# A change to a kernel

A Trainium2 kernel in Tile for eight cores. Each change is traced through the code before it is run; then its result is given, and at the end why.

## The reference

~~~python
import jax, jax.numpy as jnp
from jax import lax
import numpy as np
D_MODEL = 1024
BATCH = 1
SEQ = 1024
DEPTH = 1
DEC_BATCH = 1
DEC_SEQ = 2048
PAST_LEN = 128
GRID_W = 64
N_MEM = 256
HEAD_DIM = 64
N_HEADS = 8
N_KV_HEADS = 2
ATTN_W = N_HEADS * HEAD_DIM
KV_W = N_KV_HEADS * HEAD_DIM
POOL_W = 256
POOL_WINDOWS = (2, 4, 8, 16)
POOL_GROUP = POOL_W // len(POOL_WINDOWS)
N_XHEADS = 4
XATTN_W = N_XHEADS * HEAD_DIM
MIX_W = POOL_W + ATTN_W + XATTN_W
IN_W = 2 * POOL_W + 2 * ATTN_W + 2 * KV_W + 2 * XATTN_W
Q_BLOCK = 128
ROPE_THETA = 10000.0
ROPE_PAIRS = HEAD_DIM // 4
EPS = 1e-6
kernel_name = "hybrid_pool_gqa_memory_encoder"
def rms_norm(x, g):
    xf = x.astype(jnp.float32)
    y = xf * lax.rsqrt(jnp.mean(xf * xf, axis=-1, keepdims=True) + EPS)
    return (y * g.astype(jnp.float32)).astype(x.dtype)
def axial_rope(T):
    rows = T // GRID_W
    row = jnp.repeat(jnp.arange(rows), GRID_W).astype(jnp.float32)
    col = jnp.tile(jnp.arange(GRID_W), rows).astype(jnp.float32)
    freqs = ROPE_THETA ** (-jnp.arange(ROPE_PAIRS, dtype=jnp.float32) / ROPE_PAIRS)
    ang = jnp.stack([row[:, None] * freqs, col[:, None] * freqs], axis=1)
    return jnp.cos(ang), jnp.sin(ang)
def apply_rope(x, cos, sin):
    B, T, H, D = x.shape
    xr = x.astype(jnp.float32).reshape(B, T, H, 2, 2, ROPE_PAIRS)
    a, b = xr[..., 0, :], xr[..., 1, :]
    c, s = cos[None, :, None], sin[None, :, None]
    out = jnp.stack([a * c - b * s, b * c + a * s], axis=-2)
    return out.reshape(B, T, H, D).astype(x.dtype)
def multiscale_pool(u, pool_w, pool_scale):
    B, T, _ = u.shape
    uf = u.astype(jnp.float32)
    cs = jnp.concatenate([jnp.zeros((B, 1, POOL_W), jnp.float32), jnp.cumsum(uf, axis=1)], axis=1)
    t = jnp.arange(T)
    outs = []
    for g, w in enumerate(POOL_WINDOWS):
        lo = jnp.clip(t - w // 2, 0, T)
        hi = jnp.clip(t + w - w // 2, 0, T)
        sl = slice(g * POOL_GROUP, (g + 1) * POOL_GROUP)
        csg = cs[:, :, sl]
        cnt = (hi - lo).astype(jnp.float32)[None, :, None]
        mean = (jnp.take(csg, hi, axis=1) - jnp.take(csg, lo, axis=1)) / cnt
        d = (mean - uf[:, :, sl]).astype(u.dtype)
        outs.append(jnp.einsum('btc,cd->btd', d, pool_w[g]))
    return jnp.concatenate(outs, axis=-1) * pool_scale
def block_self_attention(q, k, v):
    B, T, H, D = q.shape
    G = H // N_KV_HEADS
    nb = T // Q_BLOCK
    qb = q.reshape(B, nb, Q_BLOCK, N_KV_HEADS, G, D).transpose(1, 0, 2, 3, 4, 5)
    scale = D ** -0.5
    def one_block(qblk):
        s = jnp.einsum('bqkgd,bskd->bkgqs', qblk, k, preferred_element_type=jnp.float32) * scale
        p = jax.nn.softmax(s, axis=-1)
        return jnp.einsum('bkgqs,bskd->bqkgd', p.astype(v.dtype), v)
    o = lax.map(one_block, qb)
    return o.transpose(1, 0, 2, 3, 4, 5).reshape(B, T, H * D)
def memory_attention(q, k, v):
    B, T, XH, D = q.shape
    s = jnp.einsum('bthd,bmhd->bhtm', q, k, preferred_element_type=jnp.float32) * (D ** -0.5)
    p = jax.nn.softmax(s, axis=-1)
    return jnp.einsum('bhtm,bmhd->bthd', p.astype(v.dtype), v).reshape(B, T, XH * D)
SPLITS = [int(i) for i in np.cumsum([POOL_W, POOL_W, ATTN_W, KV_W, KV_W, ATTN_W, XATTN_W])]
def hybrid_layer(x, mem, cos, sin, norm_pre, norm_post, w_in, pool_w, pool_scale,
                 q_norm, k_norm, mem_norm, w_mem_kv, w_out):
    B, T, _ = x.shape
    h = rms_norm(x, norm_pre)
    z = jnp.einsum('btd,de->bte', h, w_in)
    u_pool, g_pool, q, k, v, g_attn, q_x, g_x = jnp.split(z, SPLITS, axis=-1)
    pool_out = multiscale_pool(u_pool, pool_w, pool_scale) * jax.nn.silu(g_pool)
    q = apply_rope(rms_norm(q.reshape(B, T, N_HEADS, HEAD_DIM), q_norm), cos, sin)
    k = apply_rope(rms_norm(k.reshape(B, T, N_KV_HEADS, HEAD_DIM), k_norm), cos, sin)
    v = v.reshape(B, T, N_KV_HEADS, HEAD_DIM)
    attn_out = block_self_attention(q, k, v) * jax.nn.silu(g_attn)
    mh = rms_norm(mem, mem_norm)
    kv_m = jnp.einsum('bmd,de->bme', mh, w_mem_kv)
    k_m, v_m = jnp.split(kv_m, [XATTN_W], axis=-1)
    M = mem.shape[1]
    x_out = memory_attention(q_x.reshape(B, T, N_XHEADS, HEAD_DIM),
                             k_m.reshape(B, M, N_XHEADS, HEAD_DIM),
                             v_m.reshape(B, M, N_XHEADS, HEAD_DIM)) * jax.nn.silu(g_x)
    mix = jnp.concatenate([pool_out, attn_out, x_out], axis=-1)
    y = jnp.einsum('bte,ed->btd', mix, w_out)
    return x + rms_norm(y, norm_post)
def run_trunk(x, mem, norm_pre, norm_post, w_in, pool_w, pool_scale,
              q_norm, k_norm, mem_norm, w_mem_kv, w_out):
    cos, sin = axial_rope(x.shape[1])
    for l in range(DEPTH):
        x = hybrid_layer(x, mem, cos, sin, norm_pre[l], norm_post[l], w_in[l], pool_w[l], pool_scale[l],
                         q_norm[l], k_norm[l], mem_norm[l], w_mem_kv[l], w_out[l])
    return x
def setup_float32(seed: int = 0) -> dict:
    key = jax.random.key(0)
    ks = jax.random.split(key, 16)
    f32 = jnp.float32
    def gain(k, shape):
        return 1.0 + 0.02 * jax.random.normal(k, shape, f32)
    return {
        "x_prompt": jax.random.normal(ks[0], (BATCH, SEQ, D_MODEL), f32),
        "x_sample": jax.random.normal(ks[1], (DEC_BATCH, DEC_SEQ, D_MODEL), f32),
        "mem_prompt": jax.random.normal(ks[2], (BATCH, N_MEM, D_MODEL), f32),
        "mem_sample": jax.random.normal(ks[3], (DEC_BATCH, N_MEM, D_MODEL), f32),
        "norm_pre": gain(ks[4], (DEPTH, D_MODEL)),
        "norm_post": gain(ks[5], (DEPTH, D_MODEL)),
        "w_in": jax.random.normal(ks[6], (DEPTH, D_MODEL, IN_W), f32) * D_MODEL ** -0.5,
        "pool_w": jax.random.normal(ks[7], (DEPTH, len(POOL_WINDOWS), POOL_GROUP, POOL_GROUP), f32) * POOL_GROUP ** -0.5,
        "pool_scale": 1.0 + 0.1 * jax.random.normal(ks[8], (DEPTH, POOL_W), f32),
        "q_norm": gain(ks[9], (DEPTH, HEAD_DIM)),
        "k_norm": gain(ks[10], (DEPTH, HEAD_DIM)),
        "mem_norm": gain(ks[11], (DEPTH, D_MODEL)),
        "w_mem_kv": jax.random.normal(ks[12], (DEPTH, D_MODEL, 2 * XATTN_W), f32) * D_MODEL ** -0.5,
        "w_out": jax.random.normal(ks[13], (DEPTH, MIX_W, D_MODEL), f32) * MIX_W ** -0.5,
    }
def reference_float32(x_prompt, x_sample, mem_prompt, mem_sample, norm_pre, norm_post, w_in, pool_w, pool_scale,
              q_norm, k_norm, mem_norm, w_mem_kv, w_out):
    y_prompt = run_trunk(x_prompt, mem_prompt, norm_pre, norm_post, w_in, pool_w, pool_scale,
                         q_norm, k_norm, mem_norm, w_mem_kv, w_out)
    y_sample = run_trunk(x_sample, mem_sample, norm_pre, norm_post, w_in, pool_w, pool_scale,
                         q_norm, k_norm, mem_norm, w_mem_kv, w_out)
    return (y_prompt, y_sample)
_drawn_inputs = setup_float32
def setup_float32(seed=0):
    import zlib
    import numpy as np
    out = dict(_drawn_inputs(seed))
    spreads = {}
    factors = {'norm_pre': 2.757, 'norm_post': 3.824, 'q_norm': 8.0, 'k_norm': 8.0, 'mem_norm': 8.0}
    for name, (base, spread) in spreads.items():
        noise = np.random.default_rng([zlib.crc32(name.encode()), seed]).standard_normal(out[name].shape)
        drawn = base * np.exp(spread * noise) if base else spread * noise
        out[name] = __import__('jax').numpy.asarray(drawn.astype(out[name].dtype))
    for name, factor in factors.items():
        out[name] = (out[name] * factor).astype(out[name].dtype)
    return out
def setup_inputs():
    return {k: jnp.asarray(v).astype(jnp.bfloat16) for k, v in setup_float32(0).items()}
def reference(**inputs):
    out = reference_float32(**{k: v.astype(jnp.float32) for k, v in inputs.items()})
    return jax.tree.map(lambda v: v.astype(jnp.bfloat16), out)
~~~

## The kernel

This version passes the check below.

~~~python
import numpy as np
import concourse.bass as bass
from concourse import mybir
from concourse.libnrt import get_dma_mask_from_physical, logical_to_physical_core_id, physical_to_logical_core_id
F32 = mybir.dt.float32
F16 = mybir.dt.float16
BF16 = mybir.dt.bfloat16
AF = mybir.ActivationFunctionType
OP = mybir.AluOpType
AX = mybir.AxisListType
GROUPS = [list(range(8))]
EPS = 1e-6
def input_shard_spec():
    ax = ("core_a", "core_b", "hbm")
    return {
        "mem_prompt": (None, ax, None),
        "mem_sample": (None, ax, None),
    }
def rope_tables():
    freqs = 10000.0 ** (-np.arange(16, dtype=np.float64) / 16)
    tab = np.zeros((8, 128, 3, 2, 64), np.float32)
    p = np.arange(128)
    for c in range(8):
        for j, t in enumerate((256 * c + p, 256 * c + 128 + p, 128 * c + p)):
            row = (t // 64)[:, None] * freqs
            col = (t % 64)[:, None] * freqs
            tab[c, :, j, 0] = np.concatenate([np.cos(row), np.cos(row), np.cos(col), np.cos(col)], 1)
            tab[c, :, j, 1] = np.concatenate([-np.sin(row), np.sin(row), -np.sin(col), np.sin(col)], 1)
    return tab.reshape(8, 128, 384)
def edge_tables():
    tab = np.ones((8, 128, 2, 5, 8), np.float32)
    for c in range(8):
        for half in range(2):
            for hi in range(2):
                w = (2, 4, 8, 16)[2 * half + hi]
                for e, (T, t0) in enumerate(((2048, 256 * c), (2048, 256 * c + 248), (1024, 128 * c), (1024, 128 * c + 120))):
                    t = t0 + np.arange(8)
                    cnt = np.clip(t + w // 2, 0, T) - np.clip(t - w // 2, 0, T)
                    tab[c, hi * 64:hi * 64 + 64, half, e] = w / cnt
                tab[c, hi * 64:hi * 64 + 64, half, 4] = 1.0 / w
    return tab.reshape(8, 128, 80)
def halo_masks():
    m = np.ones((8, 96, 1), np.float32)
    m[0, 64:72] = 0
    m[0, 80:88] = 0
    m[7, 72:80] = 0
    m[7, 88:96] = 0
    return m
U0, GP0, Q0, K0, GA0, QX0, GX0 = 0, 256, 512, 1024, 1280, 1792, 2048
TC = (8, 136, 280)
KP, VP, KM, VMEM = 0, 256, 388, 516
NT = 416
def mates(arm):
    node, phys = divmod(arm, 128)
    logical = physical_to_logical_core_id(phys, node)
    return [node * 128 + logical_to_physical_core_id(logical - logical % 8 + r, node, trn_type="TRN2") for r in range(8)]
def routes(arm):
    m = mates(arm)
    assert all(k // 8 == arm // 8 for k in m)
    return m.index(arm), m[0] % 128, get_dma_mask_from_physical(arm % 128, m[0] % 128)
def kernel(tc, ins, outs):
    nc = tc.nc
    xp, xs = ins["x_prompt"], ins["x_sample"]
    rope_d = nc.inline_tensor(rope_tables(), name="rope_tab")
    edge_d = nc.inline_tensor(edge_tables(), name="edge_tab")
    mask_d = nc.inline_tensor(halo_masks(), name="halo_mask")
    ident_d = nc.inline_tensor(np.eye(128, dtype=np.float16), name="ident_tab")
    from contextlib import ExitStack
    from itertools import chain
    es = ExitStack()
    with es:
        st = es.enter_context(tc.sbuf_pool(name="st", bufs=1))
        wk = es.enter_context(tc.sbuf_pool(name="wk", bufs=2))
        wk1 = es.enter_context(tc.sbuf_pool(name="wk1", bufs=1))
        pp = es.enter_context(tc.sbuf_pool(name="pp", bufs=6))
        wpool = tc.sbuf_pool(name="wpool", bufs=1)
        wp = wpool.__enter__()
        psA = es.enter_context(tc.psum_pool(name="psA", bufs=2))
        psB = es.enter_context(tc.psum_pool(name="psB", bufs=2))
        psC = es.enter_context(tc.psum_pool(name="psC", bufs=2))
        psD = es.enter_context(tc.psum_pool(name="psD", bufs=2))
        x_t = [st.tile([128, 1024], BF16, name=f"x{j}") for j in range(3)]
        x3 = st.tile([96, 1024], BF16, name="x3")
        ident = st.tile([128, 128], F16, name="ident")
        g18 = st.tile([18, 128], BF16, name="g18")
        nrm_qk = st.tile([128, 2, 64], BF16, name="nrm_qk")
        nc.scalar.dma_start(out=ident[:], in_=ident_d[:, :])
        nc.scalar.dma_start(out=g18[0:8, :], in_=ins["norm_pre"][0].rearrange("(a p) -> a p", p=128))
        nc.scalar.dma_start(out=g18[8:16, :], in_=ins["mem_norm"][0].rearrange("(a p) -> a p", p=128))
        nc.scalar.dma_start(out=g18[16:18, :], in_=ins["pool_scale"][0].rearrange("(a p) -> a p", p=128))
        nc.scalar.dma_start(out=nrm_qk[:, 1, :], in_=ins["k_norm"][0:1, :].broadcast_to([128, 64]))
        nc.scalar.dma_start(out=nrm_qk[:, 0, :], in_=ins["q_norm"][0:1, :].broadcast_to([128, 64]))
        pid = nc.sync.partition_id()
        nc.sync.dma_start(out=x_t[0][:], in_=xs[0, bass.ds(pid * 256, 128), :])
        nc.sync.dma_start(out=x_t[1][:], in_=xs[0, bass.ds(pid * 256 + 128, 128), :])
        w_in = wp.tile([128, 8, 2304], BF16, name="w_in")
        w_in_d = ins["w_in"][0].rearrange("(kt p) n -> p kt n", p=128)
        def load_w(c0, n):
            return nc.sync.dma_start(out=w_in[:, :, c0:c0 + n], in_=w_in_d[:, :, c0:c0 + n])
        load_w(K0, 256)
        rope = st.tile([128, 3, 2, 64], F32, name="rope")
        nc.sync.dma_start(out=rope[:].rearrange("p a b c -> p (a b c)"), in_=rope_d[bass.ds(pid, 1), :, :].rearrange("a p f -> (a p) f"))
        load_w(Q0, 512)
        load_w(GA0, 512)
        nc.sync.dma_start(out=x_t[2][:], in_=xp[0, bass.ds(pid * 128, 128), :])
        nc.sync.dma_start(out=x3[0:32, :], in_=ins["mem_prompt"][0])
        nc.sync.dma_start(out=x3[32:64, :], in_=ins["mem_sample"][0])
        nc.sync.dma_start(out=x3[64:72, :], in_=xp[0, bass.ds((pid * 128 + 1016) % 1024, 8), :])
        nc.sync.dma_start(out=x3[72:80, :], in_=xp[0, bass.ds((pid * 128 + 128) % 1024, 8), :])
        nc.sync.dma_start(out=x3[80:88, :], in_=xs[0, bass.ds((pid * 256 + 2040) % 2048, 8), :])
        nc.sync.dma_start(out=x3[88:96, :], in_=xs[0, bass.ds((pid * 256 + 256) % 2048, 8), :])
        mask = st.tile([96, 1], F32, name="mask")
        nc.sync.dma_start(out=mask[:], in_=mask_d[bass.ds(pid, 1), :, :].rearrange("a p f -> (a p) f"))
        w_mem = wp.tile([128, 8, 512], BF16, name="w_mem")
        pw = st.tile([128, 2, 128], BF16, name="pw")
        edge = st.tile([128, 2, 5, 8], F32, name="edge")
        w_out = st.tile([128, 8, 1024], BF16, name="w_out")
        gpost = st.tile([128, 1024], BF16, name="gpost")
        def order(later, earlier):
            tc.add_manual_dep(later.ins, earlier.ins.name, mybir.DependencyInfo(mybir.DependencyClass.NoSync, mybir.DependencyReason.DATA), reason="order")
        mark = {}
        def behind(send, *dmas):
            for dma in dmas:
                tc.add_manual_dep(dma.ins, send.ins.name, mybir.DependencyInfo(mybir.DependencyClass.Sync, mybir.DependencyReason.DATA), reason="send first")
        def loads2(send):
            load_x = load_w(QX0, 512)
            load_mem = nc.sync.dma_start(out=w_mem[:], in_=ins["w_mem_kv"][0].rearrange("(kt p) n -> p kt n", p=128))
            behind(send, load_x, load_mem, load_w(U0, 512))
        def loads3(send):
            pwd = ins["pool_w"][0].rearrange("(f b) c d -> b c f d", b=2)
            behind(
                send,
                nc.sync.dma_start(out=edge[:].rearrange("p a b c -> p (a b c)"), in_=edge_d[bass.ds(pid, 1), :, :].rearrange("a p f -> (a p) f")),
                *[nc.sync.dma_start(out=pw[b * 64:b * 64 + 64, :, b * 64:b * 64 + 64], in_=pwd[b]) for b in range(2)],
                nc.sync.dma_start(out=w_out[:], in_=ins["w_out"][0].rearrange("(kt p) n -> p kt n", p=128)),
                nc.sync.dma_start(out=gpost[:], in_=ins["norm_post"][0:1, :].broadcast_to([128, 1024])),
            )
        zero = st.tile([128, 512], F16, name="zero")
        nc.vector.memset(zero[:], 0.0)
        nhalf = st.tile([128, 16], F32, name="nhalf")
        nc.gpsimd.memset(nhalf[:], -0.5)
        warm = st.tile([128, 1], F32, name="warm")
        nc.gpsimd.memset(warm[:], 1.0)
        nc.gpsimd.tensor_tensor(warm[:], warm[:], nhalf[:, 0:1], OP.pow)
        nc.vector.memset(pw[:], 0.0)
        sS = st.tile([128, 512], F16, name="sS")
        sV = st.tile([128, 264], F16, name="sV")
        sP = st.tile([128, 772], F16, name="sP")
        nc.vector.memset(sS[:], 1.0)
        nc.vector.memset(sP[:, KP:VP], 1.0)
        nc.vector.memset(sP[:, VP:KM], 2.0)
        nc.vector.memset(sP[:, KM:772], 0.0)
        nc.vector.memset(sV[:], 2.0)
        GS = st.tile([128, 8, 512], F16, name="GS")
        GV = st.tile([128, 8, 264], F16, name="GV")
        GP = st.tile([128, 8, 772], F16, name="GP")
        QA = [st.tile([128, 4, 128], F16, name=f"QA{j}") for j in range(3)]
        QB = [st.tile([128, 4, 128], F16, name=f"QB{j}") for j in range(3)]
        for j in range(3):
            nc.vector.memset(QA[j][64:65, :, :], 0.0)
            nc.vector.memset(QB[j][0:64, :, :], 0.0)
        gT = st.tile([128, 18], F32, name="gT")
        fixed = tc.manual_schedule(engines={mybir.EngineType.PE, mybir.EngineType.Pool})
        fixed.__enter__()
        warmup = psC.tile([128, 512], F32, name="c")
        def keep_warm(n):
            for _ in range(n):
                nc.tensor.matmul(warmup[:], lhsT=zero[:, 0:128], rhs=zero[:], start=True, stop=True)
        keep_warm(9)
        ps = psC.tile([128, 512], F32, name="c")
        nc.tensor.matmul(ps[:, 0:18], lhsT=g18[:], rhs=ident[0:18, 0:18], start=True, stop=True)
        keep_warm(9)
        nc.vector.tensor_copy(gT[:], ps[:, 0:18])
        psch = st.tile([128, 2], F32, name="psch")
        nc.vector.tensor_scalar(psch[:], gT[:, 16:18], 0.5, None, OP.mult)
        swap = nrm_qk[:].rearrange("p a (x b i) -> p a x b i", x=2, b=2)
        tabs = [st.tile([128, 3, 2, 64], F32, name=f"tab{a}") for a in range(2)]
        hT = st.tile([128, 8, NT], F16, name="hT")
        memT = st.tile([128, 8, 64], F16, name="memT")
        def rstd_of(ssq, n, scale, rows=128, tag="rstd"):
            v = wk.tile([128, 16], F32, name="var_" + tag)
            var = nc.gpsimd.tensor_scalar(v[:rows, :n], ssq, scale, EPS, OP.mult, OP.add)
            if tag in mark:
                order(var, mark[tag])
            r = wk.tile([128, 16], F32, name=tag)
            mark["pow"] = nc.gpsimd.tensor_tensor(r[:rows, :n], v[:rows, :n], nhalf[:rows, :n], OP.pow)
            return r
        def prep(j):
            x, rows = (x_t[j], 128) if j < 3 else (x3, 96)
            junk = wk1.tile([128, 1024], BF16, name="junk")
            ssq = wk.tile([128, 1], F32, name="ssq")
            square = nc.scalar.activation(junk[:rows, :], x[:rows, :], AF.Square, accum_out=ssq[:rows, :])
            if j > 1:
                order(square, mark["sq"])
            yield
            r = rstd_of(ssq[:rows, :], 1, 1.0 / 1024, rows)
            if j == 3:
                nc.gpsimd.tensor_mul(r[:96, 0:1], r[:96, 0:1], mask[:])
            yield
            h = wk.tile([128, 1024], F16, name="h")
            scaled = nc.vector.tensor_scalar(h[:rows, :], x[:rows, :], r[:rows, 0:1], None, OP.mult)
            if j == 3:
                order(scaled, mark["h"])
            yield
            pt = psC.tile([128, 8, 128], F16, name="c")
            for kt in range(8):
                nc.tensor.transpose(pt[:, kt, 0:rows], h[:rows, kt * 128:kt * 128 + 128], ident[:rows, :rows])
            yield
            if j < 3:
                for kt in range(4, 8 * (j == 2)):
                    mark["sq"] = nc.scalar.mul(hT[:, kt, TC[j]:TC[j] + 128], pt[:, kt, :], gT[:, kt:kt + 1])
                for a in range(0, 4 if j == 2 else 8, 4):
                    mark["h"] = nc.vector.tensor_mul(hT[:, a:a + 4, TC[j]:TC[j] + 128], pt[:, a:a + 4, :], gT[:, a:a + 4].unsqueeze(2).broadcast_to([128, 4, 128]))
            else:
                nc.vector.tensor_mul(memT[:], pt[:, :, 0:64], gT[:, 8:16].unsqueeze(2).broadcast_to([128, 8, 64]))
                for src, dst in ((64, 272), (72, 408), (80, 0), (88, 264)):
                    nc.vector.tensor_mul(hT[:, :, dst:dst + 8], pt[:, :, src:src + 8], gT[:, 0:8].unsqueeze(2).broadcast_to([128, 8, 8]))
            yield
        def idle(n):
            for _ in range(n):
                yield
        def tok_mm(ps, j, c0, n):
            for kt in range(8):
                nc.tensor.matmul(ps, lhsT=hT[:, kt, TC[j]:TC[j] + 128], rhs=w_in[:, kt, c0:c0 + n], start=kt == 0, stop=kt == 7)
        def rope_apply(out, z, j, a, nh, eng):
            sq = wk.tile([128, nh * 64], F32, name="sq_%d" % a)
            nc.scalar.activation(sq[:, :nh * 64], z, AF.Square)
            yield
            ss = wk.tile([128, 16], F32, name=f"ss{a}")
            nc.vector.tensor_reduce(ss[:, :nh], sq[:, :nh * 64].rearrange("p (h d) -> p h d", d=64), AX.X, OP.add)
            r = rstd_of(ss[:, :nh], nh, 1.0 / 64, tag=f"rstd_h{a}")
            yield
            t1 = wk.tile([128, nh * 64], F32, name="t1_%d" % a)
            t2 = wk.tile([128, nh * 64], F32, name="t2_%d" % a)
            if eng is nc.gpsimd:
                zs = wk1.tile([128, 512], F32, name="zs")
                nc.scalar.copy(zs[:], z)
                z = zs[:]
            zv = z.rearrange("p (h d) -> p h d", d=64)
            z5 = z.rearrange("p (h x b i) -> p h x b i", x=2, b=2, i=16)
            t15 = t1[:, :nh * 64].rearrange("p (h d) -> p h d", d=64)
            t25 = t2[:, :nh * 64].rearrange("p (h x b i) -> p h x b i", x=2, b=2, i=16)
            C = tabs[a][:, j, 0, :].unsqueeze(1).broadcast_to([128, nh, 64])
            S = tabs[a][:, j, 1, :].rearrange("p (x b i) -> p x b i", x=2, b=2)
            first = eng.tensor_mul(t15, zv, C)
            if eng is nc.gpsimd:
                order(first, mark["pow"])
            yield
            for b in range(2):
                second = eng.tensor_mul(t25[:, :, :, b, :], z5[:, :, :, 1 - b, :],
                                        S[:, :, b, :].unsqueeze(1).broadcast_to([128, nh, 2, 16]))
                if eng is nc.gpsimd:
                    order(second, mark["pow"])
            yield
            eng.tensor_add(t1[:, :nh * 64], t1[:, :nh * 64], t2[:, :nh * 64])
            last = eng.tensor_mul(out, t15, r[:, :nh].unsqueeze(2).broadcast_to([128, nh, 64]))
            if eng is nc.gpsimd:
                mark["rstd_h0"] = last
            elif nh == 8:
                mark["q0"] = last
            yield
        def kv(j, pool, tag):
            ps = pool.tile([128, 512], F32, name=tag)
            tok_mm(ps[:, 0:256], j, K0, 256)
            kr = wk.tile([128, 128], F16, name="kr")
            yield
            yield from rope_apply(kr[:].rearrange("p (h d) -> p h d", d=64), ps[:, 0:128], j, 1, 2, nc.vector)
            yield from idle(1 if j < 2 else 4)
            if j < 2:
                vdst = sV[:, j * 132:j * 132 + 132]
                ka, kb = sS[0:64, j * 128:j * 128 + 128], sS[64:128, 256 + j * 128:256 + j * 128 + 128]
            else:
                vdst = sP[:, VP:VP + 132]
                ka, kb = sP[0:64, 0:128], sP[64:128, 128:256]
            pt = psC.tile([128, 128], F16, name="c")
            nc.tensor.transpose(pt[:], kr[:], ident[:])
            yield
            nc.vector.tensor_copy(ka, pt[0:64, :])
            moved = nc.scalar.copy(kb, pt[64:128, :])
            if j == 1:
                mark["sq"] = moved
            nc.scalar.copy(vdst.rearrange("p (h d) -> p h d", d=66)[:, :, 0:64], ps[:, 128:256].rearrange("p (h d) -> p h d", d=64))
            yield
        def memkv():
            ps = psC.tile([128, 512], F32, name="c")
            for f in range(2):
                for kt in range(8):
                    nc.tensor.matmul(ps[:, f * 64:f * 64 + 64], lhsT=w_mem[:, kt, f * 128:f * 128 + 128], rhs=memT[:, kt, :], start=kt == 0, stop=kt == 7)
                yield
            nc.scalar.copy(sP[:, KM:KM + 128], ps[:, 0:128])
            ps2 = psC.tile([128, 512], F32, name="c")
            for kt in range(8):
                nc.tensor.matmul(ps2[0:64, 0:256], lhsT=memT[:, kt, :], rhs=w_mem[:, kt, 256:512], start=kt == 0, stop=kt == 7)
            yield
            nc.scalar.copy(sP[0:64, VMEM:VMEM + 256], ps2[0:64, 0:256])
            yield
        def gather(dst, src, stream):
            with tc.collective(replica_groups=GROUPS, shared_outs=[dst[:]], sems=1, stream=stream) as cc:
                (recv,) = cc.sems
                inc = cc.remote_dma_broadcast_einops(dst[:], src[:], remote_sem=recv, repeat="R p f -> S p R f")
                cc.wait_inc(recv, inc, acquire=[dst[:]])
            return cc.last_trigger
        def qproj(j, pool, tag, eng):
            ps = pool.tile([128, 512], F32, name=tag)
            for kt in range(8):
                nc.tensor.matmul(ps[:], lhsT=hT[:, kt, TC[j]:TC[j] + 128], rhs=w_in[:, kt, Q0:Q0 + 512], start=kt == 0, stop=kt == 7)
                if kt % 2:
                    yield
            qr = wk.tile([128, 4, 2, 64], F16, name="qr")
            yield from rope_apply(qr[:].rearrange("p a b d -> p b a d"), ps[:], j, 0, 8, eng)
            yield from idle(6)
            pt = psA.tile([128, 4, 128], F16, name="a") if j == 0 else psC.tile([128, 4, 128], F16, name="c")
            for p in range(4):
                nc.tensor.transpose(pt[:, p, :], qr[:, p, :, :].rearrange("p b d -> p (b d)"), ident[:])
            yield
            nc.scalar.copy(QA[j][0:64, :, :], pt[0:64, :, :])
            (nc.vector.tensor_copy if j == 0 else nc.scalar.copy)(QB[j][64:128, :, :], pt[64:128, :, :])
            yield
        gate = [st.tile([128, 768], F16, name=f"gate{j}") for j in range(3)]
        def silu2(out, z, n, split=False):
            if split:
                t = wk.tile([128, 512], F16, name="tanh16")
                zs = wk.tile([128, 512], F16, name="z16")
                order(nc.scalar.activation(t[:, :n], z, AF.Tanh, scale=0.5), mark["sq"])
                nc.scalar.copy(zs[:, :n], z)
                yield
                nc.scalar.add(t[:, :n], t[:, :n], 1.0)
                yield
                order(nc.vector.tensor_mul(out, t[:, :n], zs[:, :n]), mark["h"])
            else:
                t = wk.tile([128, 512], F32, name="tanh")
                nc.scalar.activation(t[:, :n], z, AF.Tanh, scale=0.5)
                yield
                order(nc.vector.scalar_tensor_tensor(out, t[:, :n], 1.0, z, OP.add, OP.mult), mark["q0"])
        def gates(j, c0, n, o):
            ps = psC.tile([128, 512], F32, name="c")
            for kt in range(8):
                nc.tensor.matmul(ps[:, 0:n], lhsT=hT[:, kt, TC[j]:TC[j] + 128], rhs=w_in[:, kt, c0:c0 + n], start=kt == 0, stop=kt == 7)
                if kt % 2:
                    yield
            yield from silu2(gate[j][:, o:o + n], ps[:, 0:n], n, j > 0)
            yield
        QX = st.tile([128, 2, NT], F16, name="QX")
        def feat_mm(ps, c0):
            for kt in range(8):
                nc.tensor.matmul(ps[:, 0:NT], lhsT=w_in[:, kt, c0:c0 + 128], rhs=hT[:, kt, :], start=kt == 0, stop=kt == 7)
                if kt % 2:
                    yield
        def qx():
            for f in range(2):
                ps = psB.tile([128, 512], F32, name="b")
                yield from feat_mm(ps, QX0 + f * 128)
                nc.scalar.mul(QX[:, f, :], ps[:, 0:NT], 0.125)
                yield
        mixP = st.tile([128, 2, NT], F16, name="mixP")
        pools = {}
        def pool(f):
            ps = psC.tile([128, 512], F32, name="c")
            yield from feat_mm(ps, GP0 + f * 128)
            gp = wk.tile([128, NT], F16, name="gp")
            yield from silu2(gp[:], ps[:, 0:NT], NT)
            yield
            ps = psC.tile([128, 512], F32, name="c")
            yield from feat_mm(ps, U0 + f * 128)
            u = wk.tile([128, NT], F32, name="u")
            nc.scalar.copy(u[:], ps[:, 0:NT])
            yield
            s = wk.tile([128, NT], F32, name="s0")
            nc.gpsimd.tensor_add(s[:, 1:NT], u[:, 0:NT - 1], u[:, 1:NT])
            lo, hi = 1, NT
            if f == 0:
                s2 = wk.tile([128, NT], F32, name="s1")
                nc.gpsimd.tensor_add(s2[64:128, 2:NT - 1], s[64:128, 1:NT - 2], s[64:128, 3:NT])
                yield
                nc.gpsimd.tensor_copy(s[64:128, 2:NT - 1], s2[64:128, 2:NT - 1])
            else:
                s2 = wk.tile([128, NT], F32, name="s1")
                nc.gpsimd.tensor_add(s2[:, 2:NT - 1], s[:, 1:NT - 2], s[:, 3:NT])
                yield
                s = wk.tile([128, NT], F32, name="s0")
                nc.gpsimd.tensor_add(s[:, 4:NT - 3], s2[:, 2:NT - 5], s2[:, 6:NT - 1])
                s2 = wk.tile([128, NT], F32, name="s1")
                yield
                nc.gpsimd.tensor_add(s2[64:128, 8:NT - 8], s[64:128, 4:NT - 12], s[64:128, 12:NT - 4])
                nc.gpsimd.tensor_copy(s[64:128, 8:NT - 8], s2[64:128, 8:NT - 8])
            for e, c in enumerate((8, 256, 280, 400)):
                nc.gpsimd.tensor_mul(s[:, c:c + 8], s[:, c:c + 8], edge[:, f, e, :])
            yield
            d = wk.tile([128, NT], F16, name="d")
            nc.vector.scalar_tensor_tensor(d[:, 8:408], s[:, 8:408], edge[:, f, 4, 0:1], u[:, 8:408], OP.mult, OP.subtract)
            yield
            pools[f] = pool_out(f, d, gp)
        def pool_out(f, d, gp):
            ps = psC.tile([128, 512], F32, name="c")
            nc.tensor.matmul(ps[:, 8:408], lhsT=pw[:, f, :], rhs=d[:, 8:408], start=True, stop=True)
            yield
            nc.vector.scalar_tensor_tensor(mixP[:, f, 8:408], ps[:, 8:408], psch[:, f:f + 1], gp[:, 8:408], OP.mult, OP.mult)
            yield
        nk = (16, 16, 8)
        def keys(j, b, kt):
            if j < 2:
                r, i = kt // 2, kt % 2
                k = GS[0:65, r, i * 128:i * 128 + 128] if b == 0 else GS[:, r, 256 + i * 128:256 + i * 128 + 128]
                v = GV[:, r, i * 132 + b * 66:i * 132 + b * 66 + 65]
            else:
                k = GP[0:65, kt, 0:128] if b == 0 else GP[:, kt, 128:256]
                v = GP[:, kt, VP + b * 66:VP + b * 66 + 65]
            return k, v
        def keys4(j, b, c):
            if j < 2:
                return GS[0:65, 2 * c:2 * c + 2, 0:256] if b == 0 else GS[:, 2 * c:2 * c + 2, 256:512]
            return GP[0:65, 4 * c:4 * c + 4, 0:128] if b == 0 else GP[:, 4 * c:4 * c + 4, 128:256]
        def maxes():
            post = []
            for j in range(3):
                nch = nk[j] // 4
                for b in range(2):
                    Q = QA[j][0:65] if b == 0 else QB[j][:]
                    mx = wk.tile([128, 4, 4], F32, name="mx")
                    for h in range(4):
                        for c in range(nch):
                            if j + b == 0 and c % 2:
                                ps = psD.tile([128, 512], F32, name="d")
                            else:
                                ps = psA.tile([128, 512], F32, name="a")
                            nc.tensor.matmul(ps[:], lhsT=Q[:, h, :], rhs=keys4(j, b, c), start=True, stop=True)
                            top = nc.vector.reduce_max(mx[:, h, c:c + 1], ps[:], AX.X)
                            if j + b + h == 0 and c < 2:
                                order(top, mark["h"])
                            yield
                            if post:
                                next(post[0], None) or post.pop()
                    post.append(max_row(j, b, mx[:, :, 0:nch]))
            for _ in post[0]:
                yield
        def max_row(j, b, mx):
            mneg = wk.tile([128, 4], F16, name="mneg")
            nc.vector.tensor_reduce(mneg[:], mx, AX.X, OP.max, negate=True)
            for _ in range(2):
                yield True
            ps = psA.tile([128, 512], F32, name="a")
            for h in range(4):
                nc.tensor.matmul(ps[0:65, h * 128:h * 128 + 128], lhsT=mneg[:, h:h + 1].broadcast_to([128, 65]), rhs=ident[:], start=True, stop=True)
            if b == 0:
                nc.scalar.copy(QA[j][64:65, :, :].rearrange("p h q -> p (h q)"), ps[64:65, :])
            else:
                nc.scalar.copy(QB[j][0:1, :, :].rearrange("p h q -> p (h q)"), ps[0:1, :])
            rows.add((j, b))
            yield True
        mixT = [st.tile([128, 6, 128], F16, name=f"mixT{j}") for j in range(3)]
        def attend():
            todo = [(j, b, kt) for j in range(3) for b in range(2) for kt in range(nk[j])]
            ready, ends = [], []
            acc = None
            def scores(j, b, kt):
                assert (j, b) in rows
                Q = QA[j][0:65] if b == 0 else QB[j][:]
                ps = psB.tile([128, 512], F32, name="b")
                nc.tensor.matmul(ps[:], lhsT=keys(j, b, kt)[0], rhs=Q.rearrange("p h q -> p (h q)"), start=True, stop=True)
                P = pp.tile([128, 4, 128], F16, name="P")
                nc.scalar.activation(P[:].rearrange("p h q -> p (h q)"), ps[:], AF.Exp)
                ready.append(P)
            scores(*todo[0])
            scores(*todo[1])
            for i, (j, b, kt) in enumerate(todo):
                if kt == 0:
                    acc = psD.tile([128, 4, 65], F32, name="d")
                    nc.tensor.matmul(acc[:].rearrange("p h d -> p (h d)"), lhsT=zero[:, 0:128], rhs=zero[:, 0:260], start=True, stop=False, skip_group_check=True)
                if i + 2 < len(todo):
                    scores(*todo[i + 2])
                P = ready.pop(0)
                for h in range(4):
                    nc.tensor.matmul(acc[:, h, :], lhsT=P[:, h, :], rhs=keys(j, b, kt)[1], start=False, stop=kt == nk[j] - 1, skip_group_check=True)
                if ends:
                    next(ends[0], None) or ends.pop()
                if kt == nk[j] - 1:
                    ends.append(finish(j, b, acc))
                yield
            for _ in ends[0]:
                yield
        done = set()
        rows = set()
        def finish(j, b, acc):
            rs = wk.tile([128, 4], F32, name="rs")
            nc.vector.reciprocal(rs[:], acc[:, :, 64])
            mix = wk.tile([128, 4, 64], F16, name="mix")
            nc.vector.tensor_mul(mix[:], acc[:, :, 0:64], rs[:].unsqueeze(2).broadcast_to([128, 4, 64]))
            nc.vector.tensor_mul(mix[:], mix[:], gate[j][:, b * 256:b * 256 + 256].rearrange("p (h d) -> p h d", d=64))
            yield True
            pt = psD.tile([128, 2, 128], F16, name="d")
            for i in range(2):
                nc.tensor.transpose(pt[:, i, :], mix[:, 2 * i:2 * i + 2, :].rearrange("p h d -> p (h d)"), ident[:])
            nc.vector.tensor_copy(mixT[j][:, 2 * b:2 * b + 2, :], pt[:])
            done.add((j, b))
            yield True
        VM = st.tile([128, 2, 2, 256], F16, name="VM")
        def mem_values():
            for q in range(4):
                for s in range(2):
                    src = GP[32 * s:32 * s + 32, :, VMEM:VMEM + 256].rearrange("p (t q) f -> p t q f", q=4)[:, :, q, :]
                    nc.sync.dma_start(out=VM[32 * q:32 * q + 32, s, :, :], in_=src)
        def memattn(j):
            s = 1 if j < 2 else 0
            mneg = wk.tile([128, 4], F32, name="mnegx")
            l = wk.tile([128, 4], F32, name="l")
            P = wk1.tile([128, 4, 256], F16, name="Px")
            for h in range(4):
                f, o = h // 2, h % 2 * 64
                ps = psC.tile([128, 512], F32, name="c")
                nc.tensor.matmul(ps[:, 0:256], lhsT=QX[o:o + 64, f, TC[j]:TC[j] + 128],
                                 rhs=GP[o:o + 64, :, KM + f * 64 + s * 32:KM + f * 64 + s * 32 + 32], start=True, stop=True)
                nc.vector.tensor_reduce(mneg[:, h:h + 1], ps[:, 0:256], AX.X, OP.max, negate=True)
                nc.scalar.activation(P[:, h, :], ps[:, 0:256], AF.Exp, bias=mneg[:, h:h + 1], accum_out=l[:, h:h + 1])
                yield
            pt = psC.tile([128, 8, 128], F16, name="c")
            for h in range(4):
                for t in range(2):
                    nc.tensor.transpose(pt[:, 2 * h + t, :], P[:, h, t * 128:t * 128 + 128], ident[:])
            yield
            PT = wk1.tile([128, 8, 128], F16, name="PT")
            nc.vector.tensor_copy(PT[:], pt[:])
            yield
            acc = psC.tile([128, 4, 64], F32, name="c")
            for h in range(4):
                for t in range(2):
                    nc.tensor.matmul(acc[:, h, :], lhsT=PT[:, 2 * h + t, :], rhs=VM[:, s, t, h * 64:h * 64 + 64], start=t == 0, stop=t == 1)
            yield
            rs = wk.tile([128, 4], F32, name="rsx")
            nc.vector.reciprocal(rs[:], l[:])
            nc.vector.tensor_scalar(rs[:], rs[:], 0.5, None, OP.mult)
            yield
            mix = wk.tile([128, 4, 64], F16, name="mixx")
            nc.vector.tensor_mul(mix[:], acc[:], rs[:].unsqueeze(2).broadcast_to([128, 4, 64]))
            nc.vector.tensor_mul(mix[:], mix[:], gate[j][:, 512:768].rearrange("p (h d) -> p h d", d=64))
            yield
            pt = psC.tile([128, 2, 128], F16, name="c")
            for i in range(2):
                nc.tensor.transpose(pt[:, i, :], mix[:, 2 * i:2 * i + 2, :].rearrange("p h d -> p (h d)"), ident[:])
            nc.vector.tensor_copy(mixT[j][:, 4:6, :], pt[:])
            yield
        def to_rank0(dsts, srcs, stream):
            engines = [routes(k) for k in range(512)]
            with tc.collective(replica_groups=GROUPS, shared_outs=[d[:] for d in dsts], sems=len(dsts), stream=stream) as cc:
                for arm in tc.SwitchCoreId([mybir.EngineType.Pool]):
                    rank, home, mask = engines[int(arm)]
                    for recv, dst, src in zip(cc.sems, dsts, srcs):
                        cc.remote_dma_fused([bass.RemoteDMATransfer(
                            dma_engine_mask=mask, srcs=[src],
                            dsts=[bass.Dst(dst[:, rank, :], rid=arm.pa.rid, pnc=home % 8, write_sem=recv.sem)])])
                    if rank == 0:
                        for recv, dst in zip(cc.sems, dsts):
                            cc.wait_inc(recv, sum(bin(routes(m)[2]).count("1") for m in mates(int(arm))), acquire=[dst[:]])
        def outproj(j, pool, tag):
            ps = [pool.tile([128, 512], F32, name=tag) for _ in range(2)]
            order = (0, 1, 6, 7, 2, 3, 4, 5)
            def part(i, n):
                kt = order[i]
                lhsT = mixP[:, kt, TC[j]:TC[j] + 128] if kt < 2 else mixT[j][:, kt - 2, :]
                nc.tensor.matmul(ps[n][:], lhsT=lhsT, rhs=w_out[:, kt, n * 512:n * 512 + 512], start=i == 0, stop=i == 7)
            for i in range(6):
                part(i, 0)
                part(i, 1)
                yield
            ssq = wk.tile([128, 2], F32, name="ssqy")
            junk = wk1.tile([128, 1024], BF16, name="junk")
            for n in range(2):
                part(6, n)
                part(7, n)
                nc.scalar.activation(junk[:, 0:512], ps[n][:], AF.Square, accum_out=ssq[:, n:n + 1])
                yield
            v = wk.tile([128, 2], F32, name="var_y")
            nc.gpsimd.tensor_scalar(v[:, 0:1], ssq[:, 0:1], 1024 * EPS, None, OP.add)
            nc.gpsimd.tensor_scalar(v[:, 1:2], ssq[:, 1:2], v[:, 0:1], 1.0 / 1024, OP.add, OP.mult)
            r = wk.tile([128, 1], F32, name="rstd_y")
            nc.gpsimd.tensor_tensor(r[:], v[:, 1:2], nhalf[:, 0:1], OP.pow)
            yield
            y = wk.tile([128, 1024], F16, name="y")
            ob = wk.tile([128, 1024], BF16, name="ob")
            parts = (slice(0, 256), slice(256, 1024)) if j == 2 else (slice(0, 1024),)
            hi = slice(512, 1024)
            nc.scalar.mul(y[:, hi], ps[1][:], r[:, 0:1])
            for c in (slice(0, 256), slice(256, 512)):
                nc.vector.scalar_tensor_tensor(y[:, c], ps[0][:, c], r[:, 0:1], gpost[:, c], OP.mult, OP.mult)
                nc.vector.tensor_add(ob[:, c], y[:, c], x_t[j][:, c])
            nc.vector.tensor_mul(y[:, hi], y[:, hi], gpost[:, hi])
            nc.vector.tensor_add(ob[:, hi], y[:, hi], x_t[j][:, hi])
            yield
            to_rank0(R[j], [ob[:, c] for c in parts], f"o{j}")
            if j < 2:
                dst = outs[1][0].rearrange("(r t p) f -> t p r f", t=2, p=128)[j]
            else:
                dst = outs[0][0].rearrange("(r p) f -> p r f", p=128)
            for n, c in enumerate(parts):
                nc.sync.dma_start(out=dst[:, :, c], in_=R[j][n][:], cond=pid < 1)
        def run(*gens):
            for g in gens:
                for _ in g:
                    pass
        def some(gen, n):
            for _ in range(n):
                next(gen)
        R = []
        top, att = maxes(), attend()
        q = [qproj(0, psB, "b", nc.vector), qproj(1, psB, "b", nc.gpsimd), qproj(2, psB, "b", nc.gpsimd)]
        ga = [gates(j, GA0, 512, 0) for j in range(3)]
        gx = [gates(j, GX0, 256, 512) for j in range(3)]
        kvs = [kv(0, psA, "a"), kv(1, psA, "a"), kv(2, psC, "c")]
        run(prep(0), prep(1))
        nc.gpsimd.tensor_scalar(nrm_qk[:, 0, :], nrm_qk[:, 0, :], 0.125, None, OP.mult)
        for a in (1, 0):
            nc.gpsimd.tensor_mul(tabs[a][:, :, 0, :], rope[:, :, 0, :], nrm_qk[:, a, :].unsqueeze(1).broadcast_to([128, 3, 64]))
            tv = tabs[a][:, :, 1, :].rearrange("p j (x b i) -> p j x b i", x=2, b=2)
            rv = rope[:, :, 1, :].rearrange("p j (x b i) -> p j x b i", x=2, b=2)
            for b in range(2):
                nc.gpsimd.tensor_mul(tv[:, :, :, b, :], rv[:, :, :, b, :], swap[:, a, :, 1 - b, :].unsqueeze(1).broadcast_to([128, 3, 2, 16]))
        some(kvs[0], 1)
        some(kvs[1], 1)
        some(q[0], 3)
        run(kvs[0])
        some(q[0], 2)
        some(q[1], 1)
        run(kvs[1])
        send_k = gather(GS, sS, "s")
        some(q[1], 3)
        preps = prep(2), prep(3)
        some(q[0], 4)
        some(preps[0], 2)
        some(q[1], 2)
        send_v = gather(GV, sV, "v")
        order(send_v, send_k)
        loads2(send_v)
        some(preps[1], 2)
        some(ga[0], 4)
        some(ga[1], 1)
        run(q[0])
        some(preps[0], 1)
        some(ga[1], 3)
        run(ga[0], preps[0])
        def lane1():
            yield from q[1]
            yield from q[2]
            yield from qx()
            yield from memattn(0)
            yield from pool(0)
            yield from pool(1)
            yield from pools[0]
        def lane2():
            yield from kvs[2]
            yield from ga[1]
            yield from preps[1]
            yield from ga[2]
            yield from memkv()
            loads3(gather(GP, sP, "p"))
            mem_values()
            for j in range(3):
                yield from gx[j]
        def lane3():
            wpool.__exit__(None, None, None)
            rp = es.enter_context(tc.sbuf_pool(name="rp", bufs=1, reuse_waits="tile"))
            R.extend([rp.tile([128, 8, 1024], BF16, name=f"R{j}")] for j in range(2))
            R.append([rp.tile([128, 8, n], BF16, name=f"R2_{n}") for n in (256, 768)])
            yield from idle(12)
            yield from pools[1]
            while (0, 1) not in done:
                yield
            yield from outproj(0, psC, "c")
            yield from memattn(1)
            yield from memattn(2)
            while (1, 1) not in done:
                yield
            yield from outproj(1, psA, "a")
        def lanes():
            a, b = lane1(), lane2()
            live = [a, b]
            while live:
                for g in list(live):
                    try:
                        next(g)
                        yield
                    except StopIteration:
                        live.remove(g)
            yield from lane3()
        work, due = lanes(), 0.0
        for i in range(80 + 22):
            next(top, None)
            if i == 12:
                fixed.__exit__(None, None, None)
            if i >= 22:
                next(att, None)
            due += 1.9 if i < 22 else 2
            while due >= 1:
                due -= 1
                next(work, None)
        run(top, work)
        tail = outproj(2, psC, "c")
        some(tail, 6)
        run(att, tail)
~~~

## The check

Each version is built for the chip and then run in the instruction-level simulator with its race detector on. The run must end, and the outputs must be finite and agree with the reference within bounds. A version can fail by a data race, a semaphore race, a deadlock, NaN or inf, wrong values, a read of memory that it has not written, or a refusal by the build. The simulator fills memory that was never written with NaN and refuses most reads of bytes that still belong to an earlier tile. Tile gives a tile its slot at its first write; tiles of one tag take their slots in the order in which the code first writes them, while other ready work may be reordered; a deadlock over slots is found when the kernel is built.

## Change 1, to the kernel above

~~~diff
--- before.py
+++ after.py
@@ -265,7 +265,7 @@
             kr = wk.tile([128, 128], F16, name="kr")
             yield
             yield from rope_apply(kr[:].rearrange("p (h d) -> p h d", d=64), ps[:, 0:128], j, 1, 2, nc.vector)
-            yield from idle(1 if j < 2 else 4)
+            yield from idle(1 if j < 2 else 2)
             if j < 2:
                 vdst = sV[:, j * 132:j * 132 + 132]
                 ka, kb = sS[0:64, j * 128:j * 128 + 128], sS[64:128, 256 + j * 128:256 + j * 128 + 128]
@@ -349,8 +349,13 @@
         def qx():
             for f in range(2):
                 ps = psB.tile([128, 512], F32, name="b")
-                yield from feat_mm(ps, QX0 + f * 128)
-                nc.scalar.mul(QX[:, f, :], ps[:, 0:NT], 0.125)
+                for c, n in ((8, 256), (280, 128)):
+                    for kt in range(8):
+                        nc.tensor.matmul(ps[:, c:c + n], lhsT=w_in[:, kt, QX0 + f * 128:QX0 + f * 128 + 128], rhs=hT[:, kt, c:c + n], start=kt == 0, stop=kt == 7)
+                        if kt % 4 == 3:
+                            yield
+                for c, n in ((8, 256), (280, 128)):
+                    nc.scalar.mul(QX[:, f, c:c + n], ps[:, c:c + n], 0.125)
                 yield
         mixP = st.tile([128, 2, NT], F16, name="mixP")
         pools = {}
@@ -639,16 +644,20 @@
         def lane1():
             yield from q[1]
             yield from q[2]
-            yield from qx()
-            yield from memattn(0)
+            while "halo" not in done:
+                yield
             yield from pool(0)
             yield from pool(1)
             yield from pools[0]
+            yield from memattn(0)
+            yield from pools[1]
         def lane2():
+            yield from ga[1]
+            yield from ga[2]
+            yield from qx()
             yield from kvs[2]
-            yield from ga[1]
             yield from preps[1]
-            yield from ga[2]
+            done.add("halo")
             yield from memkv()
             loads3(gather(GP, sP, "p"))
             mem_values()
@@ -659,8 +668,6 @@
             rp = es.enter_context(tc.sbuf_pool(name="rp", bufs=1, reuse_waits="tile"))
             R.extend([rp.tile([128, 8, 1024], BF16, name=f"R{j}")] for j in range(2))
             R.append([rp.tile([128, 8, n], BF16, name=f"R2_{n}") for n in (256, 768)])
-            yield from idle(12)
-            yield from pools[1]
             while (0, 1) not in done:
                 yield
             yield from outproj(0, psC, "c")
@@ -687,7 +694,7 @@
                 fixed.__exit__(None, None, None)
             if i >= 22:
                 next(att, None)
-            due += 1.9 if i < 22 else 2
+            due += 1.6 if i < 22 else 2
             while due >= 1:
                 due -= 1
                 next(work, None)
~~~

### Trace

1. The hunks in order.
 - `kv`: `idle(4)` becomes `idle(2)` for j = 2, so the transpose of `kr` (tag "c") is emitted two trips earlier.
 - `qx`: the 416-column `feat_mm` becomes two accumulation groups, columns 8:264 and 280:408, in one psB "b" bank. Two `nc.scalar.mul` calls then write the same columns of `QX`.
 - `lane1`: `qx` leaves. A wait on `"halo"` is added, the pools run before `memattn(0)`, and `pools[1]` joins at the end.
 - `lane2`: the order becomes `ga[1]`, `ga[2]`, `qx`, `kvs[2]`, `preps[1]`, the flag, `memkv`, the gather of `GP`, `gx`.
 - `lane3`: `idle(12)` and `pools[1]` go.
 - The rate is 1.6 instead of 1.9 for i < 22.

2. The trips, counted. `lanes` alternates lane1 and lane2. By the end of i = 21, 1.6 × 22 = 35.2 gives 35 steps: lane1 18, lane2 17. After that come two steps per i. `q[1]` made 6 of its 17 yields earlier, so it takes lane1 trips 1–11 and `q[2]` takes 12–28. In lane2, `ga[1]` has 3 of 7 yields left (1–3), `ga[2]` is 4–10, `qx` 11–20, `kvs[2]` 21–30 (1 + 5 + 2 + 2 yields), `preps[1]` 31–33. The flag is set in trip 34, where `memkv` also starts (34–37). The gather falls in trip 38, which is step 76, at i = 42.

3. Does `qx` read halo columns of `hT` before `preps[1]` writes them? The halos are 0:8, 264:272, 272:280 and 408:416. The new reads are `hT[:, kt, c:c + n]` with 8:264 and 280:408, exactly the blocks of `TC = (8, 136, 280)` that prep(0), prep(1) and prep(2) wrote before the lanes. Operand widths are 256 and 128, legal for a matmul. `QX` keeps its halo columns unwritten, and its one reader is `lhsT=QX[o:o + 64, f, TC[j]:TC[j] + 128]`, so no unwritten column is read.

4. Can the second group harm the first in the shared bank? Its `start=kt == 0` clears written bits over the whole bank while data stays, as the Trainium skill's PSUM page states. The first group's kt = 7 is emitted before that start, so nothing of the first group still accumulates. For the first group to be cut, chunk two's start would have to be scheduled ahead of chunk one. Its inputs are the same weight load and `hT` columns written later than chunk one's, so it is not ready sooner, and it also has the later code position. The two multiplies read after both groups and write F16 in SBUF from ScalarE. The values equal the old ones on the used columns.

5. Slots of psB "b". `q[1]`'s tile is last read by `nc.scalar.copy(zs[:], z)` in lane1 trip 1. The first `qx` tile opens in lane2 trip 11 and ends at trip 15; `q[2]`'s opens in lane1 trip 12, its last read being trip 18 (step 35). The second `qx` tile opens in trip 16, after the first one's multiplies. At i = 22 `attend` emits three score tiles while this second tile has only its first group emitted. Could a score tile wait on a slot whose release is later in program order? Yes, but `fixed.__exit__` ran at i = 12, so the remaining `qx` matmuls are ready work that needs no new slot and may go ahead. The other slot is also returned by the score's own `AF.Exp`. No cycle forms.

6. Slots of psC "c". The fixed PE part covers 19 steps: lane1 10, lane2 9. It opens the `ga[2]` tile (lane2 trip 4, released at trip 8) and the `q[1]` transpose tile (lane1 trip 10). Their predecessors, `ga[1]`'s and prep(2)'s, have last reads already emitted. Later `kvs[2]` holds one "c" over trips 21–30; `q[2]`'s transpose uses the other at 27–28 and `kvs[2]`'s own transpose opens at 29. Afterwards lane1 pools hold one and lane2 holds one at a time. `memattn(0)` begins in lane1 trip 66, when lane2 has ended (trip 57). The opened tiles can all be released.

7. Does moving `kvs[2]` later let the `maxes` of j = 2 read `GP` before it is filled? `maxes` yields 32 times for j = 0 and 32 for j = 1, so j = 2 starts at i = 64. The gather is at i = 42, with `kvs[2]`'s `sP` writes before it. `QA[2]` and `QB[2]` finish in lane1 trip 28, step 55, i = 31; j = 1 needs `QA[1]` at i = 32 and has it by i = 13. `attend` reads `GP` later still.

8. The pool under its new guard. `"halo"` enters `done` only after `preps[1]` has emitted all four `hT` halo writes, so pool(0), in lane1 trips 35–48, reads every column 0:416 written. Lane2 never depends on lane1, so the wait loop ends. `edge` and `pw` are loaded by `loads3` in lane2 trip 38; the first `edge` read is lane1 trip 47. Trips 49–63 are pool(1), 64–65 `pools[0]`, 66–75 `memattn(0)`, 76–77 `pools[1]`, whose dictionary entry was set at the end of pool(1).

9. `memattn(0)` needs `GP`, `VM`, `QX` and `gate[0][:, 512:768]`. The first two are emitted at lane2 trip 38, `QX` by 20, and `gx[0]` by 43. All precede lane1 trip 66. The finishing code reads `gate[1]` and `gate[2]` columns 0:512, done by trip 10.

10. Marks and held tiles. `order(..., mark["sq"])` in `ga[1]` finds prep(2)'s entry, and `mark["h"]`, `mark["q0"]` and `mark["pow"]` exist before the lanes; each manual edge points to an earlier instruction, so these edges form no cycle among themselves. prep(3)'s `rstd` tile now lives longer, but no later allocation uses tag "rstd". The wk tags "d" and "gp" have two slots for f = 0 and 1.

11. Lane3 starts at step 135, i = 72. `wpool.__exit__` follows every reader of `w_in` and `w_mem`. `(0, 1)` is done at i = 55 and `(1, 1)` at i = 87, both inside the 102 trips, so neither while loop spins for ever. `mixP` and `mixT[0]` are written before `outproj(0)`.

12. Weighing: the riskiest new access is `qx` reading `hT` before the halos exist, and the ranges (8, 256) and (280, 128) close it. Next is the pool's full-width read, closed by the flag after `preps[1]`. No step leaves a fault open; what remains is the scheduler's handling of "b" slots around i = 22. The forecast is that the version passes.

Verdict before the run: it passes the check (chance of passing: 88 in 100).

### Result

The version passed the check.

## Why change 1 passed

A near version gave wrong values:

~~~text
AssertionError: relative error 7.389955e-01 > 2e-2
assert 0.7389954991767801 < 0.02
~~~

From that version to this one:

~~~diff
--- before.py
+++ after.py
@@ -350,10 +350,9 @@
             for f in range(2):
                 ps = psB.tile([128, 512], F32, name="b")
-                for kt in range(8):
-                    for c, n in ((8, 256), (280, 128)):
-                        nc.tensor.matmul(ps[:, c:c + n], lhsT=w_in[:, kt, QX0 + f * 128:QX0 + f * 128 + 128], rhs=hT[:, kt, c:c + n],
-                                         start=kt == 0, stop=kt == 7, skip_group_check=True)
-                    if kt % 2:
-                        yield
+                for c, n in ((8, 256), (280, 128)):
+                    for kt in range(8):
+                        nc.tensor.matmul(ps[:, c:c + n], lhsT=w_in[:, kt, QX0 + f * 128:QX0 + f * 128 + 128], rhs=hT[:, kt, c:c + n], start=kt == 0, stop=kt == 7)
+                        if kt % 4 == 3:
+                            yield
                 for c, n in ((8, 256), (280, 128)):
                     nc.scalar.mul(QX[:, f, c:c + n], ps[:, c:c + n], 0.125)
~~~

The easiest place to break was `qx`, where two accumulation groups share one psB "b" bank and the same partitions. The Trainium skill's PSUM page gives the deciding rule: a matmul with `start` clears the written bits of the whole 2 KiB bank in its quadrants, not only of its own columns, and a later matmul without it overwrites where the bit is clear.

In this version `for kt in range(8):` stands inside `for c, n in ((8, 256), (280, 128)):`. The group on 8:264 has issued kt = 7 before the group on 280:408 issues its `start=kt == 0`. The second clear removes bits but leaves the finished sums, and both `nc.scalar.mul` calls read them intact.

The near version had the loops the other way round. At kt = 0 the first chunk wrote 8:264, then the second chunk's start cleared the bank. At kt = 1 the first chunk found its bits clear and overwrote, so its kt = 0 product was lost. The sample tokens' queries to the memory were then short of one eighth of the contraction, and with sharp softmax weights the output moved far: `relative error 7.389955e-01 > 2e-2`, finite and wrong. `skip_group_check=True` stood on those matmuls, likely silencing the group check.

On a chip. No chip run of this version is shown, and a pass in the simulator leaves that open.

The trace in hindsight. The forecast was right. Step 4 decided it: it names the bank-wide clear and that kt = 7 of the first group precedes the second start. Its support for that order on the PE (data readiness, code position) is reasoning about the scheduler, which the pass bears out for this build.

Step 11 is false in "Lane3 starts at step 135, i = 72": 35 steps are done by the end of i = 21 and two follow per i, so i = 71 covers steps 134 and 135, and lane3 starts at i = 71. Nothing rests on the difference, since `(0, 1)` is done at i = 55. In step 5, `qx` yields 5 times per f, so its trips 11–15 and 16 hold.

The pass settles step 5's open doubt about "b" slots near i = 22, which rested partly on a guess about the scheduler.

To carry over. When a change splits one accumulation into column groups within a single PSUM bank, check the loop order: each group must have issued its last matmul before the next group's `start`, since that start clears the written bits of the whole bank in the quadrants written.
